# A change to a kernel

A Trainium2 kernel in Tile for eight cores. Each change is traced through the code before it is run; then its result is given, and at the end why.

## The inputs

From the reference program:

~~~python
D_MODEL = 1024
BATCH = 1
SEQ = 512
DEPTH = 2
N_A_LAYERS = DEPTH // 2
N_B_LAYERS = DEPTH - N_A_LAYERS
FOX_HEADS = 16
FOX_HEAD_DIM = D_MODEL // FOX_HEADS
FOX_WIDTH = FOX_HEADS * FOX_HEAD_DIM
FOX_IN_COLS = 3 * FOX_WIDTH + FOX_HEADS
MLA_HEADS = 8
QK_NOPE_DIM = 128
QK_ROPE_DIM = 64
V_HEAD_DIM = 128
Q_LORA_RANK = 384
KV_LORA_RANK = 256
ROPE_BASE = 10000.0
D_FF = 4 * D_MODEL
Q_BLOCK = 128
EPS = 1e-6
kernel_name = "yoco_fox_mla_hybrid"
_drawn_inputs = setup_float32
def setup_float32(seed: int = 0) -> dict:
    key = jax.random.key(0)
    ks = jax.random.split(key, 24)
    def w(k, shape, fan_in):
        return jax.random.normal(k, shape, jnp.float32) * (fan_in ** -0.5)
    def gain(k, shape):
        return 1.0 + 0.02 * jax.random.normal(k, shape, jnp.float32)
    return {
        "x": jax.random.normal(ks[0], (BATCH, SEQ, D_MODEL), jnp.float32),
        "norm_mix_g": gain(ks[1], (DEPTH, D_MODEL)),
        "norm_ffn_g": gain(ks[2], (DEPTH, D_MODEL)),
        "fox_w_in": w(ks[3], (N_A_LAYERS, D_MODEL, FOX_IN_COLS), D_MODEL),
        "fox_b_f": 1.0 + 0.1 * jax.random.normal(ks[4], (N_A_LAYERS, FOX_HEADS), jnp.float32),
        "fox_w_out": w(ks[5], (N_A_LAYERS, FOX_WIDTH, D_MODEL), FOX_WIDTH),
        "kv_norm_g": gain(ks[6], (D_MODEL,)),
        "mla_w_kv_a": w(ks[7], (D_MODEL, KV_LORA_RANK + QK_ROPE_DIM), D_MODEL),
        "mla_kv_a_norm_g": gain(ks[8], (KV_LORA_RANK,)),
        "mla_w_kv_b": w(ks[9], (KV_LORA_RANK, MLA_HEADS * (QK_NOPE_DIM + V_HEAD_DIM)), KV_LORA_RANK),
        "mla_w_q_a": w(ks[10], (N_B_LAYERS, D_MODEL, Q_LORA_RANK), D_MODEL),
        "mla_q_a_norm_g": gain(ks[11], (N_B_LAYERS, Q_LORA_RANK)),
        "mla_w_q_b": w(ks[12], (N_B_LAYERS, Q_LORA_RANK, MLA_HEADS * (QK_NOPE_DIM + QK_ROPE_DIM)), Q_LORA_RANK),
        "mla_w_out": w(ks[13], (N_B_LAYERS, MLA_HEADS * V_HEAD_DIM, D_MODEL), MLA_HEADS * V_HEAD_DIM),
        "ffn_w_up": w(ks[14], (DEPTH, D_MODEL, D_FF), D_MODEL),
        "ffn_w_down": w(ks[15], (DEPTH, D_FF, D_MODEL), D_FF),
        "final_norm_g": gain(ks[16], (D_MODEL,)),
    }
def setup_float32(seed=0):
    import zlib
    import numpy as np
    out = dict(_drawn_inputs(seed))
    spreads = {}
    factors = {'norm_mix_g': 3.684,
     'kv_norm_g': 8.0,
     'mla_kv_a_norm_g': 8.0,
     'mla_q_a_norm_g': 8.0,
     'final_norm_g': 2.848}
    for name, (base, spread) in spreads.items():
        noise = np.random.default_rng([zlib.crc32(name.encode()), seed]).standard_normal(out[name].shape)
        drawn = base * np.exp(spread * noise) if base else spread * noise
        out[name] = __import__('jax').numpy.asarray(drawn.astype(out[name].dtype))
    for name, factor in factors.items():
        out[name] = (out[name] * factor).astype(out[name].dtype)
    return out
def setup_inputs():
    return {k: jnp.asarray(v).astype(jnp.bfloat16) for k, v in setup_float32(0).items()}
~~~

## The kernel

This version passes the check below.

~~~python
import numpy as np
import concourse.bass as bass
from concourse import mybir
BF = mybir.dt.bfloat16
F32 = mybir.dt.float32
FP = mybir.dt.float16
A = mybir.ActivationFunctionType
OP = mybir.AluOpType
AX = mybir.AxisListType
G = [list(range(8))]
T = 512
SIZES = (256, 256)
OFF = tuple(sum(SIZES[:i]) for i in range(len(SIZES)))
NS = len(SIZES)
EPS = 1e-6
NEG = -1e30
C8 = ("core_a", "core_b", "hbm")
def input_shard_spec():
    return {
        "fox_b_f": (None, C8),
        "mla_w_kv_b": (None, C8),
        "mla_w_q_b": (None, None, C8),
        "ffn_w_up": (None, None, C8),
        "ffn_w_down": (None, C8, None),
    }
def _tables():
    inv = 1.0 / (10000.0 ** (np.arange(0, 64, 2, dtype=np.float32) / 64))
    ang = np.arange(T, dtype=np.float32)[:, None] * inv[None, :]
    c, s = np.cos(ang).T.astype(np.float32), np.sin(ang).T.astype(np.float32)
    tcs = np.concatenate([np.concatenate([c] * 4, 0), np.concatenate([s] * 4, 0)], 1)
    tk = np.concatenate([c, c, s, s], 0)
    i = np.arange(128)
    ident = np.eye(128)
    ms = np.where(i[None, :] > i[:, None], NEG, 0.0)
    sel = np.zeros((128, 256))
    sel[0:2, 0:128] = 1
    sel[2:4, 128:256] = 1
    cb = np.concatenate([ms, sel], 1)
    tri = (i[:, None] <= i[None, :]).astype(np.float32)
    return tcs, tk, cb, ident, tri
ENG = {"PE": mybir.EngineType.PE, "ACT": mybir.EngineType.Activation, "DVE": mybir.EngineType.DVE, "SP": mybir.EngineType.SP, "AQ": mybir.EngineType.Activation}
SEM = 130.0
RATE = 331.0
class View:
    def __init__(self, vt, idx, post=None):
        self.vt, self.idx, self.post = vt, idx, post
        sub = vt.ids[idx[1:]] if len(idx) > 1 else vt.ids
        p = idx[0]
        a, b, _ = p.indices(vt.shape[0])
        self.box = (a, b, int(sub.min()), int(sub.max()) + 1)
        self.n = sub.size
    def f(self, fn):
        return View(self.vt, self.idx, fn)
    def ap(self):
        r = self.vt.real[self.idx]
        return self.post(r) if self.post else r
class VT:
    def __init__(self, pg, shape, dt, tag, name):
        self.shape, self.dt, self.tag, self.name = shape, dt, tag, name
        self.ids = np.arange(int(np.prod(shape[1:]))).reshape(shape[1:])
        self.psum = tag == "ps"
        self.real, self.slot, self.left = None, None, 0
        self.acc = []
    def __getitem__(self, idx):
        return View(self, idx if isinstance(idx, tuple) else (idx,))
def touch(a, b):
    return a[0] < b[1] and b[0] < a[1] and a[2] < b[3] and b[2] < a[3]
class Clock:
    TICK, FULL, HOT, REST, NEED = 3413.3, 1 / 2.4, 1 / 1.95, 1 / 1.2, 3060.0
    def __init__(self):
        self.cols, self.streak = {}, {}
    def tick(self, t):
        return int((t + 1525.0) // self.TICK)
    def rate(self, k):
        if k not in self.streak:
            self.streak[k] = (self.streak.get(k - 1, 0) + 1) if self.cols.get(k - 1, 0.0) >= self.NEED else 0
        return (self.REST, self.FULL)[self.streak[k]] if self.streak[k] < 2 else self.HOT
    def run(self, t, cols, floor):
        left = cols
        while left > 0:
            k = self.tick(t)
            r = self.rate(k)
            end = (k + 1) * self.TICK - 1525.0
            n = min(left, max((end - t) / r, 1.0))
            self.cols[k] = self.cols.get(k, 0.0) + n
            left -= n
            t += n * r
        return t + floor
    def behind(self, t):
        k = self.tick(t)
        part = (t + 1525.0) / self.TICK - k
        return self.cols.get(k, 0.0) < self.NEED * min(1.15, 0.15 + 1.4 * part)
class Op:
    __slots__ = ("engs", "cost", "emit", "preds", "succs", "lat", "prio", "npred", "ready", "vts", "start", "end", "eng", "names", "gate", "bonus", "xfer", "idx", "stage", "cols")
class Program:
    def __init__(self, tc, sb, pp, counts):
        self.tc, self.sb, self.pp, self.counts = tc, sb, pp, counts
        self.ops = []
        self.n = 0
        self.stage = ""
        self.bonus, self.after = {}, {}
    def tile(self, shape, dt, nm, tag=None):
        self.n += 1
        return VT(self, list(shape), dt, tag or nm + f"_{self.n}", f"{nm}_{self.n}")
    def op(self, engs, cost, emit, reads, writes, lat=SEM, xfer=0.0, cols=0.0):
        o = Op()
        o.engs = engs if isinstance(engs, tuple) else (engs,)
        o.cost = cost if isinstance(cost, dict) else {e: cost for e in o.engs}
        o.cols = cols
        o.emit, o.lat, o.xfer, o.stage = emit, lat, xfer, self.stage
        o.preds, o.succs, o.gate, o.names = set(), set(), None, []
        o.vts = {v.vt for v in reads + writes}
        o.idx = len(self.ops)
        for v in reads:
            for w, box, other in v.vt.acc:
                if w and touch(box, v.box):
                    o.preds.add(other)
        for v in writes:
            for w, box, other in v.vt.acc:
                if touch(box, v.box):
                    o.preds.add(other)
        o.preds.discard(o)
        for v in writes:
            b = v.box
            v.vt.acc = [(w, x, q) for w, x, q in v.vt.acc if not (b[0] <= x[0] and x[1] <= b[1] and b[2] <= x[2] and x[3] <= b[3])]
            v.vt.acc.append((True, b, o))
        for v in reads:
            v.vt.acc.append((False, v.box, o))
        for v in o.vts:
            v.left += 1
        for p in o.preds:
            p.succs.add(o)
        self.ops.append(o)
        return o
    def schedule(self):
        for o in reversed(self.ops):
            c = min(o.cost.values()) + o.lat + o.xfer
            o.prio = c + max((s.prio for s in o.succs), default=0.0)
            o.npred, o.ready, o.start = len(o.preds), self.after.get(o.stage, 0.0), None
        for o in self.ops:
            o.prio += self.bonus.get(o.stage, 0.0)
        engs = sorted({e for o in self.ops for e in o.engs})
        free = {e: 0.0 for e in engs}
        link = 0.0
        clock = Clock()
        slots = {k: [0.0] * n for k, n in self.counts.items()}
        waiting = [o for o in self.ops if o.npred == 0]
        order, t = [], 0.0
        todo = len(self.ops)
        while todo:
            done = later = False
            for e in engs:
                if free[e] > t:
                    continue
                best, alt = None, None
                if e == "SP" and link > t + 2000.0:
                    later = True
                    continue
                for o in waiting:
                    if e not in o.engs or o.ready > t:
                        continue
                    if best is not None and o.prio <= best.prio:
                        continue
                    if len(o.engs) > 1:
                        other = [x for x in o.engs if x != e][0]
                        if max(free[other], t) + o.cost[other] < t + o.cost[e]:
                            alt = o
                            continue
                    need = {}
                    for v in o.vts:
                        if v.tag in slots and v.slot is None:
                            need[v.tag] = need.get(v.tag, 0) + 1
                    if any(sum(1 for x in slots[k] if x <= t) < c for k, c in need.items()):
                        continue
                    best = o
                if best is None:
                    continue
                o = best
                done = True
                waiting.remove(o)
                for v in sorted(o.vts, key=lambda v: v.name):
                    if v.tag in slots and v.slot is None:
                        k = min((x, i) for i, x in enumerate(slots[v.tag]))[1]
                        v.slot = k
                        slots[v.tag][k] = float("inf")
                o.eng, o.start = e, t
                o.end = clock.run(t, o.cols, 0.0) if e == "PE" else t + o.cost[e]
                free[e] = o.end
                if o.xfer:
                    a = max(link, o.end + 700.0)
                    link = a + o.xfer
                    o.end = link
                    o.gate = a
                for v in o.vts:
                    v.left -= 1
                    if v.left == 0 and v.tag in slots:
                        slots[v.tag][v.slot] = o.end + SEM
                for s in o.succs:
                    s.npred -= 1
                    s.ready = max(s.ready, o.end + (o.lat if e != "PE" or "PE" not in s.engs else 0.0))
                    if s.npred == 0:
                        waiting.append(s)
                order.append(o)
                todo -= 1
            if not done:
                nxt = [free[e] for e in engs if free[e] > t] + [o.ready for o in waiting if o.ready > t]
                nxt += [x for s in slots.values() for x in s if t < x < float("inf")]
                if later:
                    nxt.append(link - 2000.0)
                nt = min(x for x in nxt if x > t)
                if free["PE"] <= t < self.fill_until and t > 600.0 and clock.behind(t):
                    f = Op()
                    f.engs, f.eng, f.vts, f.names, f.idx, f.stage, f.gate, f.xfer = ("PE",), "PE", (), None, -1, "fill", None, 0.0
                    f.start, f.end, f.emit, f.cost = t, clock.run(t, 128.0, 0.0), self.filler, {"PE": 60.0}
                    free["PE"] = f.end
                    order.append(f)
                    nt = min(nt, f.end)
                t = nt
        self.order = order
        self.length = max(o.end for o in order)
        self.order = order = [o for o in order]
        return order
    def issue(self, hold):
        ends = sorted(((o.end, o.idx, o) for o in self.order if o.eng in ("PE", "ACT", "DVE") and o.names is not None))
        with self.tc.manual_schedule(engines=set(ENG.values())):
            for o in self.order:
                for v in sorted(o.vts, key=lambda v: v.name):
                    if v.real is None:
                        pool = self.pp if v.psum else self.sb
                        tag = f"{v.tag}{v.slot}" if v.slot is not None else v.tag
                        v.real = pool.tile(v.shape, v.dt, name=v.name, tag=tag, bufs=1)
                r = o.emit(o.eng)
                o.names = [i.ins.name for i in r]
                if o.eng == "SP" and o.start > hold:
                    early = [x for x in ends if x[0] < o.start and x[2].names]
                    if early:
                        self.tc.add_manual_dep(r[0].ins, early[-1][2].names[-1], mybir.DependencyInfo(mybir.DependencyClass.Sync, mybir.DependencyReason.SCHED_ONLY), reason="load after")
BONUS = {"first": 9e5, "x0": 4e5, "w0": 3.5e5, "w1": 3e5, "w2": 2e5, "w3": 1.5e5, "x1": 1e5, "qkv.0": 1e5, "hT.0": 2e5, "hT.1": 2e4, "fox.0": 5e4, "out0.0": 5e4, "up0.0": 3e4, "down0.0": 3e4, "mla.0": 3e4, "attn.0": 2e4, "out1.0": 1e4, "fold": -1e4, "fin": -1e5}
FILL = 1e9
AFTER = {"fin": 45000.0, "fold": 15000.0}
def kernel(tc, ins, outs):
    nc = tc.nc
    import ml_dtypes
    t_cs, t_k, t_cb, t_id, t_tri = _tables()
    d_cs = nc.inline_tensor(t_cs, "tab_cs")
    d_k = nc.inline_tensor(t_k, "tab_k")
    d_cb = nc.inline_tensor(t_cb.astype(ml_dtypes.bfloat16), "tab_cb")
    d_id = nc.inline_tensor(t_id.astype(ml_dtypes.bfloat16), "tab_id")
    d_tri = nc.inline_tensor(t_tri, "tab_tri")
    with tc.sbuf_pool(name="sb", bufs=1) as sb, tc.psum_pool(name="ps", bufs=1) as pp:
        _build(tc, nc, ins, outs, sb, pp, d_cs, d_k, d_cb, d_id, d_tri)
def _build(tc, nc, ins, outs, sb, pp, d_cs, d_k, d_cb, d_id, d_tri):
    counts = {"ps": 7, "junk": 1, "xg": 2, "ab": 2, "xin": 7, "hT": 1, "dg": 2, "pt": 4, "pf": 4, "sqb": 4, "t1": 4, "wo": 2, "ta": 4, "sq": 3}
    alias = {"ya": "wo", "wout": "wo", "part": "xin", "wdn1": "hT", "t2": "t1"}
    pg = Program(tc, sb, pp, counts)
    E = {"ACT": nc.scalar, "DVE": nc.vector}
    def t(shape, dt=BF, nm="t"):
        tag = alias.get(nm, nm)
        return pg.tile(shape, dt, nm, tag if tag in counts else None)
    def ps(shape=(128, 512), dt=F32):
        return pg.tile(shape, dt, "ps", "ps")
    def w16(v):
        return v.vt.dt != F32 and not v.vt.psum
    def pe(items, rate=1.0):
        cost, reads, writes, cols = 0.0, [], [], 0.0
        for out, l, r, st, sp in items:
            n = l.n if sp is not None and False else r.n
            c = max(32.0, n) * (4.0 if r.vt.dt == F32 else 1.0) * rate
            cols += c
            cost += c * 0.5
            reads += [l, r]
            writes.append(out)
        def emit(_):
            res = []
            for out, l, r, st, sp in items:
                if sp is None:
                    res.append(nc.tensor.transpose(out.ap(), l.ap(), r.ap()))
                else:
                    res.append(nc.tensor.matmul(out.ap(), l.ap(), r.ap(), start=st, stop=sp))
            return res
        return pg.op("PE", cost, emit, reads, writes, cols=cols)
    def acc(out, pairs, first=True, last=True):
        n = len(pairs)
        return [(out, l, r, first and i == 0, last and i == n - 1) for i, (l, r) in enumerate(pairs)]
    def acost(src, n, ptr):
        return 53 + 0.83 * n + 93 * ptr + (0 if src.vt.psum else 93)
    def act(out, in_, func, scale=1.0, bias=0.0, accum=None):
        reads = [in_] + [x for x in (scale, bias) if isinstance(x, View)]
        ptr = len(reads) - 1 + (accum is not None)
        def emit(_):
            kw = {}
            if accum is not None:
                kw["accum_out"] = accum.ap()
            if not (isinstance(bias, float) and bias == 0.0):
                kw["bias"] = bias.ap() if isinstance(bias, View) else bias
            if not (isinstance(scale, float) and scale == 1.0):
                kw["scale"] = scale.ap() if isinstance(scale, View) else scale
            return [nc.scalar.activation(out.ap(), in_.ap(), func, **kw)]
        return pg.op("ACT", acost(in_, in_.n, ptr), emit, reads, [out] + ([accum] if accum is not None else []))
    def vcost(out, srcs, n, four):
        if any(s.vt.psum for s in srcs):
            f = 0.52 if all(s.vt.dt != F32 for s in srcs) and len(srcs) == 1 else 1.04
            return 65 + f * n
        if all(w16(s) for s in srcs) and w16(out):
            return 68 + (0.26 if four else 0.52) * n
        return 68 + 1.04 * n
    def ts(out, in0, s1, s2=None, op0=OP.mult, op1=None):
        reads = [in0] + [x for x in (s1, s2) if isinstance(x, View)]
        def emit(_):
            a = s1.ap() if isinstance(s1, View) else s1
            b = s2.ap() if isinstance(s2, View) else s2
            kw = dict(op0=op0)
            if op1 is not None:
                kw["op1"] = op1
            return [nc.vector.tensor_scalar(out.ap(), in0.ap(), a, b, **kw)]
        return pg.op("DVE", vcost(out, [in0], in0.n, True) + 60, emit, reads, [out])
    def tt(out, in0, in1, op):
        return pg.op("DVE", vcost(out, [in0, in1], out.n, False), lambda _: [nc.vector.tensor_tensor(out.ap(), in0.ap(), in1.ap(), op=op)], [in0, in1], [out])
    def stt(out, in0, sc, in1, op0, op1):
        reads = [in0, in1] + ([sc] if isinstance(sc, View) else [])
        return pg.op("DVE", 65 + 1.04 * out.n, lambda _: [nc.vector.scalar_tensor_tensor(out.ap(), in0.ap(), sc.ap() if isinstance(sc, View) else sc, in1.ap(), op0=op0, op1=op1)], reads, [out])
    def copy(out, in_, scale=None, engs=("ACT", "DVE")):
        ptr = isinstance(scale, View)
        reads = [in_] + ([scale] if ptr else [])
        def emit(e):
            o, i = out.ap(), in_.ap()
            s = scale.ap() if ptr else scale
            if e == "ACT":
                return [nc.scalar.copy(o, i) if s is None else nc.scalar.activation(o, i, A.Copy, scale=s)]
            return [nc.vector.tensor_copy(o, i) if s is None else nc.vector.tensor_scalar(o, i, s, None, op0=OP.mult)]
        cost = {"ACT": acost(in_, in_.n, ptr), "DVE": vcost(out, [in_], in_.n, True) + (60 if ptr else 0)}
        return pg.op(engs, {e: cost[e] for e in engs}, emit, reads, [out])
    def recip(out, in_):
        return pg.op("DVE", 70 + 6.2 * in_.n, lambda _: [nc.vector.reciprocal(out.ap(), in_.ap())], [in_], [out])
    def rsqrt(out, in_, scale, bias):
        act(out, in_, A.Ln, scale=scale, bias=bias)
        act(out, out, A.Exp, scale=-0.5)
    def load(out, src, eng="SP", nbytes=None, slow=1.0):
        e = {"SP": nc.sync, "GQ": nc.gpsimd, "AQ": nc.scalar}[eng]
        b = nbytes or (out.box[1] - out.box[0]) * out.n * (4 if out.vt.dt == F32 else 2)
        return pg.op(eng, 700.0, lambda _: [e.dma_start(out=out.ap(), in_=src())], [], [out], lat=1000.0, xfer=b / RATE * slow)
    nx = [0]
    def exch(kind, out, src):
        nx[0] += 1
        stream = f"st{nx[0]}"
        b = {"ag": 8, "a2a": 1, "rs": 2 * 8 / 8, "gat": 8}[kind] * (src.box[1] - src.box[0]) * src.n * 2
        kw = {"ag": dict(repeat="R p k n -> S p k R n"),
              "a2a": dict(rearrange="R p (S n) -> S p R n"),
              "rs": dict(reduce="R p m (S n) -> S p m n", op=OP.add),
              "gat": dict(repeat="R p f -> S p R f")}[kind]
        def emit(_):
            o, i = out.ap(), src.ap()
            with tc.collective(replica_groups=G, shared_outs=[o], shared_ins=[i] if kind == "rs" else [], sems=1, stream=stream) as cc:
                (sem,) = cc.sems
                inc = cc.remote_dma_broadcast_einops(o, i, remote_sem=sem, **kw)
                cc.wait_inc(sem, inc, acquire=[o], acquire_for_writing=[i] if kind == "rs" else [])
            return []
        return pg.op("POOL", 50.0, emit, [src], [out], lat=700.0 + (300.0 if kind == "rs" else 0.0), xfer=b / RATE)
    x = ins["x"]
    wi = ins["fox_w_in"]
    nc.scalar.preload_act_table_set("natural_log_exp_and_others")
    box = {}
    def get_pid():
        if "pid" not in box:
            box["pid"] = nc.sync.partition_id()
        return box["pid"]
    xin = [t([128, 1024], BF, "xin") for _ in range(4)]
    cb = t([128, 384], BF, "cb")
    idb = t([128, 128], BF, "idb")
    one = t([128, 128], BF, "one")
    onef = t([128, 128], F32, "onef")
    identb, maskS, ones = idb[:], cb[:, 0:128], one[:]
    for dst in (one, onef):
        pg.op("DVE", 100, lambda _, d=dst: [nc.vector.memset(d[:].ap(), 1.0)], [], [dst[:]])
    gro0 = t([8, 128], BF, "gro0")
    bfb = t([128, 2], BF, "bfb")
    id16 = t([128, 128], FP, "id16")
    tri = t([128, 128], F32, "tri")
    gro = t([45, 128], BF, "gro")
    pg.stage = "first"
    load(idb[:], lambda: d_id[:, :], "AQ")
    load(gro0[:], lambda: ins["norm_mix_g"][0].rearrange("(k p) -> k p", p=128), "AQ")
    pg.stage = "tab"
    load(bfb[:], lambda: ins["fox_b_f"][0, :].partition_broadcast(128), "GQ")
    load(cb[:], lambda: d_cb[:, :], "GQ")
    load(tri[:], lambda: d_tri[:, :], "GQ")
    copy(id16[:], idb[:], engs=("DVE",))
    r = 0
    goff = {}
    for nm, key, l in (("ffn0", "norm_ffn_g", 0), ("mix1", "norm_mix_g", 1), ("kv", "kv_norm_g", None),
                       ("kva", "mla_kv_a_norm_g", None), ("qa", "mla_q_a_norm_g", 0),
                       ("ffn1", "norm_ffn_g", 1), ("fin", "final_norm_g", None)):
        src = ins[key][l] if l is not None else ins[key][:]
        k = src.shape[0] // 128
        load(gro[r:r + k, :], lambda src=src: src.rearrange("(k p) -> k p", p=128), "GQ")
        goff[nm] = r
        r += k
    def load_x(i):
        load(xin[i][:], lambda: x[0, i * 128:(i + 1) * 128, :])
    pg.stage = "x0"
    load_x(0)
    load_x(1)
    pg.stage = "w0"
    w_q = t([128, 8, 128], BF, "wq")
    w_k = t([128, 8, 128], BF, "wk")
    w_v = t([128, 8, 128], BF, "wv")
    w_f = t([128, 8, 2], BF, "wf")
    def load_w(dst, off, n, slow):
        load(dst, lambda: wi[0, :, bass.ds(get_pid() * n + off, n)].rearrange("(k p) c -> p k c", p=128), slow=slow)
    load_w(w_f[:], 3072, 2, 36.0)
    pg.stage = "w1"
    load_w(w_q[:], 0, 128, 1.9)
    pg.stage = "w2"
    load_w(w_k[:], 1024, 128, 1.9)
    pg.stage = "w3"
    load_w(w_v[:], 2048, 128, 1.9)
    pg.stage = "x1"
    load_x(2)
    load_x(3)
    pg.stage = "load"
    xown = []
    for s in range(NS):
        n = SIZES[s] // 8
        xown.append(t([n, 1024], BF, "xown"))
        load(xown[s][:], lambda s=s, n=n: x[0, bass.ds(get_pid() * n + OFF[s], n), :])
    def wload(src, K, C, nm):
        w = t([128, K, C], BF, nm)
        step = max(1, 1024 // C)
        for k in range(0, K, step):
            k2 = min(K, k + step)
            load(w[:, k:k2, :], lambda k=k, k2=k2: src[k * 128:k2 * 128, :].rearrange("(k p) c -> p k c", p=128))
        return w
    w_out, w_up, w_dn = [None, None], [None, None], [None, None]
    w_out[0] = wload(ins["fox_w_out"][0], 8, 1024, "wout")
    w_up[0] = wload(ins["ffn_w_up"][0], 8, 512, "wup0")
    w_dn[0] = wload(ins["ffn_w_down"][0], 4, 1024, "wdn0")
    w_a = t([128, 8, 704], BF, "wa")
    load(w_a[:, :, 0:384], lambda: ins["mla_w_q_a"][0].rearrange("(k p) c -> p k c", p=128))
    load(w_a[:, :, 384:704], lambda: ins["mla_w_kv_a"][:, :].rearrange("(k p) c -> p k c", p=128))
    w_qb = t([128, 3, 192], BF, "wqb")
    load(w_qb[:], lambda: ins["mla_w_q_b"][0].rearrange("(k p) c -> p k c", p=128), slow=1.8)
    w_kvb = t([128, 2, 256], BF, "wkvb")
    load(w_kvb[:], lambda: ins["mla_w_kv_b"][:, :].rearrange("(k p) c -> p k c", p=128))
    cs = t([128, 2 * T], F32, "cs")
    tabk = [t([128, SIZES[s] // 8], F32, "tabk") for s in range(NS)]
    load(cs[:], lambda: d_cs[:, :])
    for s in range(NS):
        n = SIZES[s] // 8
        load(tabk[s][:], lambda s=s, n=n: d_k[:, bass.ds(get_pid() * n + OFF[s], n)])
    w_out[1] = wload(ins["mla_w_out"][0], 8, 1024, "wout")
    w_up[1] = wload(ins["ffn_w_up"][1], 8, 512, "wup1")
    hT = t([128, 8, T], FP, "hT")
    epst = t([128, 1], F32, "eps")
    pg.op("DVE", 60, lambda _: [nc.vector.memset(epst[:].ap(), EPS)], [], [epst[:]])
    warm = pp.tile([128, 128], F32, name="warm", tag="warm", bufs=1)
    def filler(_):
        return [nc.tensor.matmul(warm[:], one.real[:], one.real[:], start=True, stop=True) for _ in range(1)]
    pg.filler = filler
    gp0 = ps((128, 8))
    pe([(gp0[:], gro0[:], idb[0:8, 0:8], True, True)])
    gc0 = t([128, 8], F32, "gc0")
    copy(gc0[:], gp0[:], engs=("DVE",))
    gc = t([128, 45], F32, "gc")
    gps = ps((128, 45))
    pe([(gps[:], gro[:], idb[0:45, 0:45], True, True)])
    copy(gc[:], gps[:])
    def g(nm, k):
        return gc[:, goff[nm] + k:goff[nm] + k + 1]
    rs = t([128, 4], F32, "rs")
    rB = t([128, T], F32, "rB")
    qT = t([128, T], FP, "qT")
    kT = t([128, T], FP, "kT")
    vt = t([128, 4, 128], FP, "vt")
    fl = t([128, 4, 2], F32, "fl")
    nls = t([128, 4, 2], F32, "nls")
    pre = t([128, 5, 2], F32, "pre")
    pg.op("DVE", 60, lambda _: [nc.vector.memset(pre[:].ap(), 0.0)], [], [pre[:]])
    chl = t([128, 4, 2, 2], BF, "chl")
    crow = t([4, T], BF, "crow")
    def dims(s):
        ts_ = SIZES[s]
        return ts_, ts_ // 8, ts_ // 128, OFF[s], OFF[s] + ts_, OFF[s] // 128, (OFF[s] + ts_) // 128
    def prep(s):
        TS, N, NQ, a, b, q0, q1 = dims(s)
        tps = [ps((128, 4, TS), BF) for _ in range(2)]
        for j in range(NQ):
            for hf in range(2):
                pe([(tps[hf][:, k, j * 128:(j + 1) * 128], xin[q0 + j][:, (hf * 4 + k) * 128:(hf * 4 + k + 1) * 128], identb, True, None) for k in range(4)])
        pg.stage = f"hT.{s}"
        for kk in range(8):
            copy(hT[:, kk, a:b], tps[kk // 4][:, kk % 4, :], gc0[:, kk:kk + 1])
        pg.stage = f"qkv.{s}"
        for j in range(NQ):
            i = q0 + j
            junk = t([128, 1024], FP, "junk")
            act(junk[:], xin[i][:], A.Square, accum=rs[:, i:i + 1])
        rsl = rs[:, q0:q1]
        rsqrt(rsl, rsl, 1.0 / 1024, epst[:])
        rp = ps((128, TS))
        for j in range(NQ):
            i = q0 + j
            dg = t([128, 128], F32, "dg")
            ts(dg[:], identb, rs[:, i:i + 1])
            pe([(rp[:, j * 128:(j + 1) * 128], onef[:], dg[:], True, True)])
        copy(rB[:, a:b], rp[:])
    def qkv(s):
        TS, N, NQ, a, b, q0, q1 = dims(s)
        fp = ps((128, NQ, 2))
        for i in range(q0, q1):
            pe(acc(fp[:, i - q0, :], [(hT[:, k, i * 128:(i + 1) * 128], w_f[:, k, :]) for k in range(8)]))
            stt(fl[:, i, :], fp[:, i - q0, :], rs[:, i:i + 1], bfb[:], OP.mult, OP.add)
        fa = t([128, NQ, 2], F32, "fa")
        fe = t([128, NQ, 2], F32, "fe")
        fn = t([128, NQ, 2], F32, "fn")
        act(fa[:], fl[:, q0:q1, :], A.Abs)
        act(fe[:], fa[:], A.Exp, scale=-1.0)
        act(fe[:], fe[:], A.Ln, bias=1.0)
        ts(fn[:], fl[:, q0:q1, :], 0.0, op0=OP.min)
        tt(nls[:, q0:q1, :], fe[:], fn[:], OP.subtract)
        for i in range(q0, q1):
            tt(pre[:, i + 1, :], pre[:, i, :], nls[:, i, :], OP.add)
        cp = ps((128, NQ, 2))
        pe(acc(cp[:], [(onef[:], pre[:, q0:q1, :]), (tri[:], nls[:, q0:q1, :])]))
        copy(chl[:, q0:q1, :, 0], cp[:], engs=("DVE",))
        tt(chl[:, q0:q1, :, 1], cp[:], chl[:, q0:q1, :, 0], OP.subtract)
        rp = ps((4, TS))
        pe([(rp[:, (i - q0) * 128:(i - q0 + 1) * 128], chl[:, i, :, :].f(lambda a: a.rearrange("p h l -> p (h l)")), identb, True, True) for i in range(q0, q1)])
        copy(crow[:, a:b], rp[:])
        qp = ps((128, TS))
        pe(acc(qp[:], [(w_q[:, k, :], hT[:, k, a:b]) for k in range(8)]))
        stt(qT[:, a:b], qp[:], 0.125, rB[:, a:b], OP.mult, OP.mult)
        kp = ps((128, TS))
        pe(acc(kp[:], [(w_k[:, k, :], hT[:, k, a:b]) for k in range(8)]))
        tt(kT[:, a:b], kp[:], rB[:, a:b], OP.mult)
        for i in range(q0, q1):
            vp = ps((128, 128))
            pe(acc(vp[:], [(hT[:, k, i * 128:(i + 1) * 128], w_v[:, k, :]) for k in range(8)]))
            copy(vt[:, i, :], vp[:], rs[:, i:i + 1])
    def softmax_t(sp, kw):
        nm = t([128, 1], F32, "m")
        pg.op("DVE", 65 + 1.04 * kw, lambda _: [nc.vector.reduce_max(nm[:].ap(), sp.ap(), axis=AX.X, negate=True)], [sp], [nm[:]])
        den = t([128, 1], F32, "den")
        pf = t([128, kw], FP, "pf")
        act(pf[:], sp, A.Exp, bias=nm[:, 0:1], accum=den[:])
        recip(den[:], den[:])
        ts(pf[:], pf[:], den[:, 0:1])
        tp = ps((128, kw), FP)
        pe([(tp[:, j * 128:(j + 1) * 128], pf[:, j * 128:(j + 1) * 128], id16[:], True, None) for j in range(kw // 128)])
        pt = t([128, kw], FP, "pt")
        copy(pt[:], tp[:])
        return pt
    def fox_attn(s):
        TS, N, NQ, a, b, q0, q1 = dims(s)
        ctx = t([128, TS], FP, "ctx")
        for i in range(q0, q1):
            kw = (i + 1) * 128
            qs = slice(i * 128, (i + 1) * 128)
            pts = []
            for h in range(2):
                hp = slice(h * 64, h * 64 + 64)
                sp = ps()
                pe([(sp[:, 0:kw], qT[hp, qs], kT[hp, 0:kw], True, False),
                    (sp[:, 0:kw], cb[0:4, 128 + h * 128:256 + h * 128], crow[:, 0:kw], False, False),
                    (sp[:, i * 128:kw], identb, maskS, False, True)])
                pts.append(softmax_t(sp[:, 0:kw], kw))
            nd = ps((128, 128))
            its = [acc(nd[h * 64:h * 64 + 64, :], [(vt[:, j, h * 64:h * 64 + 64], pts[h][:, j * 128:(j + 1) * 128]) for j in range(i + 1)]) for h in range(2)]
            pe([x for pr in zip(*its) for x in pr], 0.5)
            copy(ctx[:, (i - q0) * 128:(i - q0 + 1) * 128], nd[:])
        return ctx
    xres = []
    for s in range(NS):
        n = SIZES[s] // 8
        xp = ps((128, 8, n), BF)
        pe([(xp[:, k, :], xown[s][:, k * 128:(k + 1) * 128], idb[0:n, 0:n], True, None) for k in range(8)])
        xres.append(t([128, 8, n], F32, "xres"))
        copy(xres[s][:], xp[:])
    def out_proj(s, l, ctxs, res):
        TS, N, NQ, a, b, q0, q1 = dims(s)
        cg = t([128, 8, N], FP, "cg")
        exch("a2a", cg[:], ctxs[:])
        op = ps((128, 8, N))
        x1 = t([128, 8, N], F32, "x1")
        x1b = t([128, 8, N], BF, "x1b")
        o = goff[f"ffn{l}"]
        for mh in range(2):
            pe([x for m in range(mh * 4, mh * 4 + 4) for x in acc(op[:, m, :], [(w_out[l][:, k, m * 128:(m + 1) * 128], cg[:, k, :]) for k in range(8)])])
            ms_ = slice(mh * 4, mh * 4 + 4)
            tt(x1[:, ms_, :], op[:, ms_, :], res[:, ms_, :], OP.add)
            tt(x1b[:, ms_, :], x1[:, ms_, :], gc[:, o + mh * 4:o + mh * 4 + 4].f(lambda a: a.unsqueeze(2).to_broadcast([128, 4, N])), OP.mult)
        xg = t([128, 8, 8, N], BF, "xg")
        exch("ag", xg[:], x1b[:])
        sq = t([128, 8, N], BF, "sq")
        act(sq[:], x1[:], A.Square)
        ssp = ps((128, N))
        pe(acc(ssp[:], [(ones, sq[:, k, :]) for k in range(8)]))
        st = {"x1": x1, "xg": xg}
        ms = st["ms"] = t([128, N], F32, "ms")
        ts(ms[:], ssp[:], 1.0 / 1024, EPS, OP.mult, OP.add)
        r2 = st["r2"] = t([128, N], F32, "r2")
        recip(r2[:], ms[:])
        if l == 0:
            r1 = t([128, N], F32, "r1")
            r3 = st["r3"] = t([128, N], F32, "r3")
            x1n = st["x1n"] = t([128, 8, N], F32, "x1n")
            rsqrt(r1[:], ms[:], 1.0, 0.0)
            tt(r3[:], r1[:], r2[:], OP.mult)
            tt(x1n[:], x1[:], bc(r1, 8, N), OP.mult)
        return st
    def bc(v, n, w):
        return v[:].f(lambda a: a.unsqueeze(1).to_broadcast([128, n, w]))
    def ffn_up(s, l, st):
        TS, N, NQ, a, b, q0, q1 = dims(s)
        ab = st["ab"] = t([128, 4, TS], BF, "ab")
        for m in range(4):
            up = ps((128, TS))
            pe(acc(up[:], [(w_up[l][:, k, m * 128:(m + 1) * 128], st["xg"][:, k, :, :].f(lambda a: a.rearrange("p r n -> p (r n)"))) for k in range(8)]))
            sq = t([128, TS], BF, "sqb")
            act(sq[:], up[:], A.Square)
            stt(ab[:, m, :], up[:], 0.0, sq[:], OP.is_gt, OP.mult)
    NCH = 2
    CM = 8 // NCH
    def ffn_down(s, l, st):
        TS, N, NQ, a, b, q0, q1 = dims(s)
        st["red"] = []
        for c in range(NCH):
            part = t([128, CM, TS], BF, "part")
            for mp in range(CM // 2):
                dp = ps((128, 2, TS))
                for mm in range(2):
                    m = c * CM + mp * 2 + mm
                    pe(acc(dp[:, mm, :], [(w_dn[l][:, k, m * 128:(m + 1) * 128], st["ab"][:, k, :]) for k in range(4)]))
                copy(part[:, mp * 2:mp * 2 + 2, :], dp[:])
            rd = t([128, CM, N], BF, "rd")
            exch("rs", rd[:], part[:])
            st["red"].append(rd)
    w_af = t([128, 8, 768], FP, "waf")
    w_qf = t([128, 3, 384], FP, "wqf")
    w_kf = t([128, 2, 256], FP, "wkf")
    def folds():
        for k in range(8):
            copy(w_af[:, k, 0:384], w_a[:, k, 0:384], g("mix1", k))
            copy(w_af[:, k, 384:704], w_a[:, k, 384:704], g("kv", k))
        copy(w_af[:, :, 736:768], w_af[:, :, 640:672], engs=("DVE",))
        copy(w_af[:, :, 704:736], w_af[:, :, 672:704], -1.0, engs=("DVE",))
        for k in range(3):
            copy(w_qf[:, k, 0:192], w_qb[:, k, :], g("qa", k))
        for k in range(2):
            copy(w_kf[:, k, :], w_kvb[:, k, :], g("kva", k))
        copy(w_qf[:, :, 192:256], w_qf[:, :, 128:192], engs=("DVE",))
        for o in (256, 320):
            copy(w_qf[:, :, o:o + 32], w_qf[:, :, 160:192], -1.0, engs=("DVE",))
            copy(w_qf[:, :, o + 32:o + 64], w_qf[:, :, 128:160], engs=("DVE",))
    gd = t([128, 8, 128], BF, "gd")
    def fold_fin():
        for k in range(8):
            copy(gd[:, k, :], identb, g("fin", k))
    qn = t([128, T], FP, "qn")
    q2 = t([128, T], FP, "q2")
    kn = t([128, T], FP, "kn")
    kr = t([128, T], FP, "kr")
    mv = t([128, 4, 128], FP, "mv")
    mscale = float(192 ** -0.5)
    def mla_a(s, st):
        TS, N, NQ, a, b, q0, q1 = dims(s)
        x2b = t([128, 8, N], FP, "x2b")
        x2 = st["x2"] = t([128, 8, N], F32, "x2")
        ssp = ps((128, N))
        zp = ps((128, 6, N))
        sq = t([128, 8, N], BF, "sq")
        for c in range(NCH):
            rd = st["red"][c]
            sl = slice(c * CM, (c + 1) * CM)
            ta = t([128, CM, N], F32, "ta")
            tt(ta[:], rd[:], bc(st["r3"], CM, N), OP.mult)
            tt(x2b[:, sl, :], ta[:], st["x1n"][:, sl, :], OP.add)
            act(sq[:, sl, :], x2b[:, sl, :], A.Square)
        pe([x for m in range(6) for x in acc(zp[:, m, :], [(w_af[:, k, m * 128:(m + 1) * 128], x2b[:, k, :]) for k in range(8)])])
        pe(acc(ssp[:], [(ones, sq[:, k, :]) for k in range(8)]))
        zsq = t([128, 5, N], BF, "zsq")
        act(zsq[:], zp[:, 0:5, :], A.Square)
        e = t([128, N], F32, "e")
        em = t([128, N], F32, "em")
        rk = t([128, N], F32, "rk")
        ts(em[:], st["ms"][:], EPS)
        stt(e[:], ssp[:], 1.0 / 1024, em[:], OP.mult, OP.add)
        rsqrt(rk[:], e[:], 1.0, 0.0)
        e2 = t([128, N], F32, "e2")
        ts(e2[:], e[:], EPS)
        tt(rk[:], rk[:], tabk[s][:], OP.mult)
        rp = ps((128, 2, N))
        pe(acc(rp[:, 0, :], [(ones, zsq[:, m, :]) for m in range(3)]) + acc(rp[:, 1, :], [(ones, zsq[:, 3 + m, :]) for m in range(2)]))
        rr = t([128, 2, N], F32, "rr")
        stt(rr[:, 0, :], rp[:, 0, :], 1.0 / 384, e2[:], OP.mult, OP.add)
        stt(rr[:, 1, :], rp[:, 1, :], 1.0 / 256, e2[:], OP.mult, OP.add)
        rsqrt(rr[:], rr[:], 1.0, 0.0)
        zn = t([128, 6, N], FP, "zn")
        tt(zn[:, 5, :], zp[:, 5, :], rk[:], OP.mult)
        tt(zn[:, 0:3, :], zp[:, 0:3, :], rr[:, 0:1, :].f(lambda a: a.to_broadcast([128, 3, N])), OP.mult)
        tt(zn[:, 3:5, :], zp[:, 3:5, :], rr[:, 1:2, :].f(lambda a: a.to_broadcast([128, 2, N])), OP.mult)
        zg = t([128, 6, 8, N], FP, "zg")
        exch("ag", zg[:], zn[:])
        st["zg"] = zg
        for c in range(NCH):
            sl = slice(c * CM, (c + 1) * CM)
            ta = t([128, CM, N], F32, "ta")
            tt(ta[:], st["red"][c][:], bc(st["r2"], CM, N), OP.mult)
            tt(x2[:, sl, :], ta[:], st["x1"][:, sl, :], OP.add)
    def mla_b(s, st):
        TS, N, NQ, a, b, q0, q1 = dims(s)
        def zf(k, lo=0, hi=TS):
            v = st["zg"][:, k, :, :]
            return View(v.vt, v.idx, lambda a: a.rearrange("p r n -> p (r n)")[:, lo:hi])
        def zn_(k, lo, hi):
            v = zf(k, lo, hi)
            v.n = hi - lo
            return v
        copy(kr[:, a:b], zf(5))
        pr = ps((128, TS))
        po = ps((128, TS))
        pe(acc(pr[:], [(w_qf[:, k, 128:256], zf(k)) for k in range(3)]))
        pe(acc(po[:], [(w_qf[:, k, 256:384], zf(k)) for k in range(3)]))
        t1 = t([128, TS], F32, "t1")
        t2 = t([128, TS], F32, "t2")
        stt(t1[:], pr[:], mscale, cs[:, a:b], OP.mult, OP.mult)
        stt(t2[:], po[:], mscale, cs[:, T + a:T + b], OP.mult, OP.mult)
        tt(q2[:, a:b], t1[:], t2[:], OP.add)
        pk = ps((128, TS))
        pe(acc(pk[:], [(w_kf[:, k, 0:128], zf(3 + k)) for k in range(2)]))
        copy(kn[:, a:b], pk[:])
        pn = ps((128, TS))
        pe(acc(pn[:], [(w_qf[:, k, 0:128], zf(k)) for k in range(3)]))
        copy(qn[:, a:b], pn[:], mscale)
        pv = ps((128, NQ, 128))
        pe([x for j in range(NQ) for x in acc(pv[:, j, :], [(zn_(3 + k, j * 128, (j + 1) * 128), w_kf[:, k, 128:256]) for k in range(2)])])
        copy(mv[:, q0:q1, :], pv[:])
    def mla_attn(s):
        TS, N, NQ, a, b, q0, q1 = dims(s)
        c2 = t([128, TS], FP, "ctx2")
        for i in range(q0, q1):
            kw = (i + 1) * 128
            qs = slice(i * 128, (i + 1) * 128)
            sp = ps()
            pe([(sp[:, 0:kw], qn[:, qs], kn[:, 0:kw], True, False),
                (sp[:, 0:kw], q2[:, qs], kr[:, 0:kw], False, False),
                (sp[:, i * 128:kw], identb, maskS, False, True)])
            pt = softmax_t(sp[:, 0:kw], kw)
            nd = ps((128, 128))
            pe(acc(nd[:], [(mv[:, j, :], pt[:, j * 128:(j + 1) * 128]) for j in range(i + 1)]))
            copy(c2[:, i * 128 - a:kw - a], nd[:])
        return c2
    def final(s, st):
        TS, N, NQ, a, b, q0, q1 = dims(s)
        x4 = t([128, 8, N], F32, "x4")
        x4b = t([128, 8, N], BF, "x4b")
        sq = t([128, 8, N], BF, "sq")
        for c in range(NCH):
            sl = slice(c * CM, (c + 1) * CM)
            ta = t([128, CM, N], F32, "ta")
            tt(ta[:], st["red"][c][:], bc(st["r2"], CM, N), OP.mult)
            tt(x4[:, sl, :], ta[:], st["x1"][:, sl, :], OP.add)
            copy(x4b[:, sl, :], x4[:, sl, :])
            act(sq[:, sl, :], x4[:, sl, :], A.Square)
        yps = [ps((N, 512)) for _ in range(2)]
        for hf in range(2):
            pe([(yps[hf][:, (k % 4) * 128:(k % 4 + 1) * 128], x4b[:, k, :], gd[:, k, :], True, True) for k in range(hf * 4, hf * 4 + 4)])
        sp = ps((N, 8))
        pe(acc(sp[:, 0:1], [(sq[:, k, :], one[:, 0:1]) for k in range(8)]))
        rf = t([N, 1], F32, "rf")
        rsqrt(rf[:], sp[:, 0:1], 1.0 / 1024, epst[0:N, 0:1])
        y = t([N, 1024], BF, "y")
        copy(y[:, 0:512], yps[0][:], rf[:, 0:1])
        copy(y[:, 512:1024], yps[1][:], rf[:, 0:1])
        ya = t([N, 8, 1024], BF, "ya")
        exch("gat", ya[:], y[:])
        dst = outs[0][0, a:b, :].rearrange("(r p) f -> p r f", p=N)
        pg.op("SP", 700.0, lambda _: [nc.sync.dma_start(out=dst, in_=ya[:].ap())], [ya[:]], [], lat=1000.0, xfer=TS * 2048 / RATE)
    w_dn[1] = wload(ins["ffn_w_down"][1], 4, 1024, "wdn1")
    for s in range(NS):
        pg.stage = f"qkv.{s}"
        prep(s)
        qkv(s)
    pg.stage = "fold"
    folds()
    pg.stage = "fin"
    fold_fin()
    sts = []
    def stage(nm, s):
        pg.stage = f"{nm}.{s}"
    for s in range(NS):
        stage("fox", s)
        ctx = fox_attn(s)
        stage("out0", s)
        st = out_proj(s, 0, ctx, xres[s])
        stage("up0", s)
        ffn_up(s, 0, st)
        stage("down0", s)
        ffn_down(s, 0, st)
        stage("mla", s)
        mla_a(s, st)
        mla_b(s, st)
        sts.append(st)
    for s in range(NS):
        stage("attn", s)
        c2 = mla_attn(s)
        stage("out1", s)
        st = out_proj(s, 1, c2, sts[s]["x2"])
        stage("up1", s)
        ffn_up(s, 1, st)
        stage("down1", s)
        ffn_down(s, 1, st)
        stage("final", s)
        final(s, st)
    pg.fill_until = FILL
    pg.bonus, pg.after = BONUS, AFTER
    pg.schedule()
    pg.issue(12000.0)
~~~

## The check

Each version is built for the chip and then run in the instruction-level simulator with its race detector on. The run must end, and the outputs must be finite and agree with the reference within bounds. A version can fail by a data race, a semaphore race, a deadlock, NaN or inf, wrong values, a read of memory that it has not written, or a refusal by the build. The simulator fills memory that was never written with NaN and refuses most reads of bytes that still belong to an earlier tile. Tile gives a tile its slot at its first write; tiles of one tag take their slots in the order in which the code first writes them, while other ready work may be reordered; a deadlock over slots is found when the kernel is built. The race detector takes semaphore waits and drains, with what follows from them, as order. Queue order serves between TensorE's matmuls and transposes, except in the row-tile case below; on another engine it does not order a compute instruction's write after an earlier compute instruction's read, whatever the distance. It also counts as data races, when nothing orders them, two engines on one PSUM bank and 32-partition quadrant, reads included; two matmuls from different row tiles of one tiling mode into one bank and quadrant; and two Pool instructions in which different Q7 cores both read or both write the same 16 partitions, the cores being counted from each operand's start partition. A wait on an engine's compute instruction covers its earlier compute instructions. Most reads of SBUF or PSUM bytes last written under another tensor's name are refused, padding included.

## Change 1, to the kernel above

~~~diff
--- before.py
+++ after.py
@@ -9,7 +9,7 @@
 AX = mybir.AxisListType
 G = [list(range(8))]
 T = 512
-SIZES = (256, 256)
+SIZES = (128,128,128,128)
 OFF = tuple(sum(SIZES[:i]) for i in range(len(SIZES)))
 NS = len(SIZES)
 EPS = 1e-6
@@ -89,7 +89,7 @@
     def behind(self, t):
         k = self.tick(t)
         part = (t + 1525.0) / self.TICK - k
-        return self.cols.get(k, 0.0) < self.NEED * min(1.15, 0.15 + 1.4 * part)
+        return self.cols.get(k, 0.0) < self.NEED * min(1.2, 0.15 + 1.5 * part)
 class Op:
     __slots__ = ("engs", "cost", "emit", "preds", "succs", "lat", "prio", "npred", "ready", "vts", "start", "end", "eng", "names", "gate", "bonus", "xfer", "idx", "stage", "cols")
 class Program:
@@ -126,19 +126,22 @@
             v.vt.acc.append((True, b, o))
         for v in reads:
             v.vt.acc.append((False, v.box, o))
-        for v in o.vts:
-            v.left += 1
         for p in o.preds:
             p.succs.add(o)
         self.ops.append(o)
         return o
     def schedule(self):
+        level, prio = {}, {}
+        for o in self.ops:
+            for v in o.vts:
+                v.slot, v.left = None, 0
         for o in reversed(self.ops):
+            for v in o.vts:
+                v.left += 1
             c = min(o.cost.values()) + o.lat + o.xfer
-            o.prio = c + max((s.prio for s in o.succs), default=0.0)
+            level[o] = c + max((level[s] for s in o.succs), default=0.0)
+            o.prio = max(level[o] + self.bonus.get(o.stage, 0.0), max((s.prio for s in o.succs), default=-1e9) + 1.0)
             o.npred, o.ready, o.start = len(o.preds), self.after.get(o.stage, 0.0), None
-        for o in self.ops:
-            o.prio += self.bonus.get(o.stage, 0.0)
         engs = sorted({e for o in self.ops for e in o.engs})
         free = {e: 0.0 for e in engs}
         link = 0.0
@@ -218,7 +221,6 @@
                 t = nt
         self.order = order
         self.length = max(o.end for o in order)
-        self.order = order = [o for o in order]
         return order
     def issue(self, hold):
         ends = sorted(((o.end, o.idx, o) for o in self.order if o.eng in ("PE", "ACT", "DVE") and o.names is not None))
@@ -235,7 +237,7 @@
                     early = [x for x in ends if x[0] < o.start and x[2].names]
                     if early:
                         self.tc.add_manual_dep(r[0].ins, early[-1][2].names[-1], mybir.DependencyInfo(mybir.DependencyClass.Sync, mybir.DependencyReason.SCHED_ONLY), reason="load after")
-BONUS = {"first": 9e5, "x0": 4e5, "w0": 3.5e5, "w1": 3e5, "w2": 2e5, "w3": 1.5e5, "x1": 1e5, "qkv.0": 1e5, "hT.0": 2e5, "hT.1": 2e4, "fox.0": 5e4, "out0.0": 5e4, "up0.0": 3e4, "down0.0": 3e4, "mla.0": 3e4, "attn.0": 2e4, "out1.0": 1e4, "fold": -1e4, "fin": -1e5}
+BONUS = {'first': 900000.0, 'x0': 400000.0, 'w0': 350000.0, 'w1': 300000.0, 'w2': 200000.0, 'w3': 150000.0, 'x1': 100000.0, 'qkv.0': 100000.0, 'hT.0': 200000.0, 'fin': -100000.0, 'hT.1': -2000, 'hT.2': -4000, 'hT.3': -6000, 'qkv.1': -2000, 'qkv.2': -4000, 'qkv.3': -6000, 'fox.0': 0, 'fox.1': -2000, 'fox.2': -4000, 'fox.3': -6000, 'out0.0': 0, 'out0.1': -2000, 'out0.2': -4000, 'out0.3': -6000, 'up0.0': 0, 'up0.1': -2000, 'up0.2': -4000, 'up0.3': -6000, 'down0.0': 0, 'down0.1': -2000, 'down0.2': -4000, 'down0.3': -6000, 'mla.0': 0, 'mla.1': -2000, 'mla.2': -4000, 'mla.3': -6000, 'attn.0': 0, 'attn.1': -2000, 'attn.2': -4000, 'attn.3': -6000, 'out1.0': 0, 'out1.1': -2000, 'out1.2': -4000, 'out1.3': -6000, 'up1.0': 0, 'up1.1': -2000, 'up1.2': -4000, 'up1.3': -6000, 'down1.0': 0, 'down1.1': -2000, 'down1.2': -4000, 'down1.3': -6000, 'final.0': 0, 'final.1': -2000, 'final.2': -4000, 'final.3': -6000}
 FILL = 1e9
 AFTER = {"fin": 45000.0, "fold": 15000.0}
 def kernel(tc, ins, outs):
@@ -250,7 +252,7 @@
     with tc.sbuf_pool(name="sb", bufs=1) as sb, tc.psum_pool(name="ps", bufs=1) as pp:
         _build(tc, nc, ins, outs, sb, pp, d_cs, d_k, d_cb, d_id, d_tri)
 def _build(tc, nc, ins, outs, sb, pp, d_cs, d_k, d_cb, d_id, d_tri):
-    counts = {"ps": 7, "junk": 1, "xg": 2, "ab": 2, "xin": 7, "hT": 1, "dg": 2, "pt": 4, "pf": 4, "sqb": 4, "t1": 4, "wo": 2, "ta": 4, "sq": 3}
+    counts = {"ps": 7, "junk": 1, "xg": 4, "ab": 4, "xin": 8, "hT": 1, "dg": 2, "pt": 4, "pf": 4, "sqb": 4, "t1": 4, "wo": 2, "ta": 4, "sq": 4}
     alias = {"ya": "wo", "wout": "wo", "part": "xin", "wdn1": "hT", "t2": "t1"}
     pg = Program(tc, sb, pp, counts)
     E = {"ACT": nc.scalar, "DVE": nc.vector}
~~~

### Trace

1. The diff in order.
 - `SIZES = (128,128,128,128)`: NS goes 2 to 4, TS 256 to 128, N 32 to 16, NQ 2 to 1. Every per-stream tile, collective and slice sized by these changes.
 - `behind`: the threshold for filler matmuls into the `warm` bank.
 - `op`/`schedule`: `v.left` is counted in `schedule`, slots are reset there, and `prio` becomes a max of own level plus bonus and the best successor plus 1.
 - The no-op `self.order` copy goes.
 - `BONUS` gets names for streams 0..3.
 - `counts`: xg 2 to 4, ab 2 to 4, xin 7 to 8, sq 3 to 4. This touches SBUF pool tags.

2. Shapes at N=16, TS=128. `prep(0)` transposes into `tps` (128,4,128) BF, 1024 bytes, one bank. `op` (128,8,16) F32 is 512 bytes; `zp` (128,6,16) is 384; `dp` (128,2,128) is 1024; `yps` (16,512) is 2048, exactly a bank. The last stream has a=384, b=512, q0=3, q1=4, kw=512, so `sp` fills one bank with 2048 bytes. `mv[:, 3:4, :]` and `c2[:, i*128-a:kw-a]` = 0..128 are in range. Shapes hold.

3. Ordering between streams. Does `pre[:, i+1]` for stream 3 come after stream 2? `op` adds preds by box overlap: stream 3 reads `pre[:,3,:]`, which stream 2 wrote. `kT[hp, 0:kw]` likewise overlaps earlier streams' writes. `ops` is built in program order and preds are unchanged by the diff, so readers follow writers.

4. Collective splits. `a2a` uses "R p (S n) -> S p R n" with 128/8 = 16 = N, into `cg` [128,8,16]. `rs` has `part` [128,4,128] into `rd` [128,4,16]. `gat` has `y` [16,1024] into `ya` [16,8,1024], stored as `(r p) f -> p r f` with p=16 over 128 rows. All agree.

5. The moved `left` count. Each op adds one per tile in the reversed loop and removes one when scheduled, so a slot is freed after the last op, as before. `level[s]` of a successor exists, because successors have larger indices and are visited first. Could the virtual schedule lock over slots? An op takes all its slots at once. `pt` with 4 slots could be held by four half-done fox blocks, but priorities 2000 apart favour finishing the earlier stream. Possible in principle; nothing printed makes it certain.

6. PSUM: `ps` stays at 7 banks plus `warm` = 8. Full but unchanged.

7. SBUF. Does the sum still fit? Tags named in `counts` get one buffer per slot; every other `pg.tile` has its own tag with `bufs=1`, so all coexist. Bytes per partition, rounded to 32.
 - Counted tags after the change: junk 2048, xg 4×2048=8192, ab 4×1024=4096, xin 8×2048=16384, hT 8192, dg 1024, pt 4096, pf 4096, sqb 4×256=1024, t1 4×512=2048, wo 2×16384=32768, ta 4×256=1024, sq 4×256=1024. Sum 86016.
 - Constants cb 768, idb 256, one 256, onef 512, gro0 256, bfb 32, id16 256, tri 512, gro 256 = 3104; wq, wk, wv 6144; wf 32. Sum 9280.
 - `xown`: `[n,1024]` BF is 2048 however few rows; four of them 8192.
 - wup0+wup1 16384, wdn0 8192, wa 11264, wqb 1152, wkvb 1024, cs 4096, tabk 256, eps/gc0/gc/rs 288, rB 2048, qT+kT 2048, vt 1024, fl/nls/pre/chl 160, crow 1024. Sum 48960.
 - waf 12288, wqf 2304, wkf 1024, gd 2048, qn/q2/kn/kr 4096, mv 1024. Sum 22784.

8. Per stream: ctx 256; layer-0 cg 256, x1 512, x1b 256, ms/r2/r1/r3 256, x1n 512; two rd 256; mla x2b 256, x2 512, zsq 160, e/em/rk/e2 256, rr 128, zn 192, zg 1536; ctx2 256; layer-1 cg 256, x1 512, x1b 256, ms/r2 128; two rd 256; x4 512, x4b 256, rf 32, y 2048; xres 512; fa/fe/fn 96; m and den for three softmaxes 192. Sum 10656, times four 42624.
 Total: 86016 + 9280 + 8192 + 48960 + 22784 + 42624 = 217856.

9. The limit. The Trainium skill's SBUF page gives 224 KiB active less 16 KiB descriptor scratch, about 208 KiB = 212992. The total is 4864 over. Check by the same count on the passing code: tags 88576 (xin 14336, t1 4096, sqb 2048, ta 2048, sq 1536), xown 4096, per stream 19136×2 = 38272, the rest 81024. That gives 211968, which is 1024 under the limit, so the method agrees with a build that fits.

10. Where the growth comes from: xown +4096, y +4096, xin +2048, small padded tiles, less the shrink of t1, sqb, ta and sq. Net 5888 bytes against 1024 spare. Could padding explain it? Dropping all rounding to 32 bytes saves at most about 1.5 KiB, and the rounded baseline already fits; the excess of 4864 remains. Do tiles with 16 rows share bytes? The rows of `xown` and `y` start at partition 0, and the allocation spans all partitions, so no.

11. Operands at 16 partitions: `idb[0:16,0:16]`, `epst[0:16]` and `yps` at start partition 0 are legal. `xg` rearranged "p r n -> p (r n)" is contiguous. No further fault appears.

12. Weighing: order, shapes, collectives and banks close. The slot lock of step 5 is only possible. The SBUF total of step 8 exceeds the usable size on every schedule, and allocation happens during the build, ahead of any run. The forecast is a refusal for lack of space; the residual doubt is the exact usable size, which the Trainium skill gives as approximate.

Verdict before the run: the build refuses it (chance of passing: 22 in 100).

### Result

The version passed the check.

## Why change 1 passed

A near version was refused by the build:

~~~text
ValueError: Not enough space for pool "sb" with 214.875 kb per partition, max_allocated=0 in MemoryType.SB. There was 207.8740234375 kb per partition left
Pool allocated at kernel.py:252
~~~

From that version to this one:

~~~diff
--- before.py
+++ after.py
@@ -10,5 +10,5 @@
 G = [list(range(8))]
 T = 512
-SIZES = (128,256,128)
+SIZES = (128,128,128,128)
 OFF = tuple(sum(SIZES[:i]) for i in range(len(SIZES)))
 NS = len(SIZES)
@@ -238,5 +238,5 @@
                     if early:
                         self.tc.add_manual_dep(r[0].ins, early[-1][2].names[-1], mybir.DependencyInfo(mybir.DependencyClass.Sync, mybir.DependencyReason.SCHED_ONLY), reason="load after")
-BONUS = {'first': 900000.0, 'x0': 400000.0, 'w0': 350000.0, 'w1': 300000.0, 'w2': 200000.0, 'w3': 150000.0, 'x1': 100000.0, 'qkv.0': 100000.0, 'hT.0': 200000.0, 'fin': -100000.0, 'hT.1': -2000, 'hT.2': -4000, 'qkv.1': -2000, 'qkv.2': -4000, 'fox.0': 0, 'fox.1': -2000, 'fox.2': -4000, 'out0.0': 0, 'out0.1': -2000, 'out0.2': -4000, 'up0.0': 0, 'up0.1': -2000, 'up0.2': -4000, 'down0.0': 0, 'down0.1': -2000, 'down0.2': -4000, 'mla.0': 0, 'mla.1': -2000, 'mla.2': -4000, 'attn.0': 0, 'attn.1': -2000, 'attn.2': -4000, 'out1.0': 0, 'out1.1': -2000, 'out1.2': -4000, 'up1.0': 0, 'up1.1': -2000, 'up1.2': -4000, 'down1.0': 0, 'down1.1': -2000, 'down1.2': -4000, 'final.0': 0, 'final.1': -2000, 'final.2': -4000}
+BONUS = {'first': 900000.0, 'x0': 400000.0, 'w0': 350000.0, 'w1': 300000.0, 'w2': 200000.0, 'w3': 150000.0, 'x1': 100000.0, 'qkv.0': 100000.0, 'hT.0': 200000.0, 'fin': -100000.0, 'hT.1': -2000, 'hT.2': -4000, 'hT.3': -6000, 'qkv.1': -2000, 'qkv.2': -4000, 'qkv.3': -6000, 'fox.0': 0, 'fox.1': -2000, 'fox.2': -4000, 'fox.3': -6000, 'out0.0': 0, 'out0.1': -2000, 'out0.2': -4000, 'out0.3': -6000, 'up0.0': 0, 'up0.1': -2000, 'up0.2': -4000, 'up0.3': -6000, 'down0.0': 0, 'down0.1': -2000, 'down0.2': -4000, 'down0.3': -6000, 'mla.0': 0, 'mla.1': -2000, 'mla.2': -4000, 'mla.3': -6000, 'attn.0': 0, 'attn.1': -2000, 'attn.2': -4000, 'attn.3': -6000, 'out1.0': 0, 'out1.1': -2000, 'out1.2': -4000, 'out1.3': -6000, 'up1.0': 0, 'up1.1': -2000, 'up1.2': -4000, 'up1.3': -6000, 'down1.0': 0, 'down1.1': -2000, 'down1.2': -4000, 'down1.3': -6000, 'final.0': 0, 'final.1': -2000, 'final.2': -4000, 'final.3': -6000}
 FILL = 1e9
 AFTER = {"fin": 45000.0, "fold": 15000.0}
~~~

The close call is SBUF space. `issue` gives each slot its own buffer: `tag = f"{v.tag}{v.slot}" if v.slot is not None else v.tag` with `bufs=1`, so a slot is as large as the largest tile it receives, not the largest of its kind.

With `SIZES = (128,128,128,128)`, `part` is 1024 bytes. `k = min((x, i) for i, x in enumerate(slots[v.tag]))[1]` puts the four `xin` tiles in slots 0 to 3, so the other four need 1024 each: 12288 bytes, not 16384. Only three tiles of `pt` and of `pf` reach 1024 bytes. The ceiling becomes 213248 against 212863 left (207.874 KiB in the message). The last 385 depend on which widths share slots; the pass shows that they fit.

The near version's 256-row stream doubles `xg`, `ab`, `part`, `sqb`, `t1`, `ta` and `sq` in the slots it uses. The same count bounds it at 223360; the message says 214.875 KiB, 220032. Going to four 128s takes up to 14336 from slots and adds 4224 in `xown`, `y` and small tiles. The deciding rule, slot sizing, comes from the code; the limit from the message, and the Trainium skill's SBUF page agrees with about 208 KiB.

On a chip. No chip run of this version is shown, and a pass in the simulator leaves that open.

The trace in hindsight. Step 7 went wrong. It wrote "xin 8×2048=16384", assuming that every slot of a tag takes the largest tile. The tag line in `issue` and the slot choice in `schedule` show 4×2048 + 4×1024, which is 4096 less. It also gave all four `pt` and `pf` slots 1024, though only `fox_attn` (two) and `mla_attn` (one) make tiles with `kw` of 512 per name; at least 512 more goes.

The remaining additions are right, so 217856 was a ceiling, and its 4864 over the limit proved nothing. Step 9 then took the baseline's fit as confirming the method; a ceiling below the limit cannot do that. There `part` really is 2048, so the error did not show. Step 10 repeated it: `xin` goes from 14336 to 12288, so its "xin +2048" is a fall of 2048, and with `pt` and `pf` also counted by slot the ceiling grows by 1792 (211456 to 213248), not by 5888; the excess of 4864 does not remain. Step 12 called the excess certain on every schedule, yet slot sizes follow from the schedule.

Step 5 left the slot lock open; the build and run passed, so this version does not have it.

To carry over. When a change alters stream sizes in a kernel that gives each slot its own tag, size every slot by the tiles that land in it; a sum at each tag's maximum is only a ceiling and cannot establish a refusal.
